# A change to a kernel

A Trainium2 kernel in raw Bass. Each change is traced through the code before it is run; then its result is given, and at the end why.

## The inputs

From the reference program:

~~~python
D_MODEL = 1024
BATCH = 1
SEQ = 256
DEPTH = 1
D_MIX = D_MODEL
D_CONV = D_MIX // 2
CONV_GROUPS = 8
CONV_GROUP_DIM = D_CONV // CONV_GROUPS
CONV_WIDTH = 3
GDN_HEADS = 4
GDN_HEAD_DIM = (D_MIX - D_CONV) // GDN_HEADS
GDN_WIDTH = GDN_HEADS * GDN_HEAD_DIM
GDN_CONV_WIDTH = 4
GDN_CHUNK = 64
D_FF = 2816
NORM_EPS = 1e-6
D_IN_PROJ = 3 * D_CONV + 4 * GDN_WIDTH + 2 * GDN_HEADS
CONV_DIM = 1024
CONV_KERNEL = 31
N_HEADS = 8
QK_NOPE_DIM = 128
QK_ROPE_DIM = 64
V_HEAD_DIM = 128
Q_LORA_RANK = 384
KV_LORA_RANK = 256
ROPE_THETA = 10000.0
Q_BLOCK = 128
D_FF_2 = 4 * D_MODEL
N_BRANCHES = 2
EPS = 1e-6
IN_WIDTHS = (2 * CONV_DIM, Q_LORA_RANK, KV_LORA_RANK, QK_ROPE_DIM, N_BRANCHES * D_MODEL)
IN_DIM = sum(IN_WIDTHS)
IN_SPLIT = tuple(int(v) for v in np.cumsum(IN_WIDTHS)[:-1])
_drawn_inputs = setup_inputs
def setup_inputs(seed=0):
    out = dict(first_inputs(seed))
    for name, value in second_inputs(seed + 1).items():
        if name != "x":
            out[name + "_2"] = value
    return out
def setup_inputs(seed=0):
    import zlib
    import numpy as np
    out = dict(_drawn_inputs(seed))
    spreads = {}
    factors = {'gdn_A_log': 3.783,
     'gdn_dt_bias': 8.0,
     'gdn_out_norm': 3.848,
     'ffn2_norm': 3.378,
     'b_ada_2': 3.886,
     'g_pre_mix_2': 7.503,
     'g_post_mix_2': 8.0,
     'g_pre_mlp_2': 8.0,
     'g_post_mlp_2': 8.0,
     'conv_b_2': 52.902,
     'conv_norm_g_2': 7.974,
     'conv_norm_b_2': 64.0,
     'q_norm_g_2': 8.0,
     'kv_norm_g_2': 8.0}
    for name, (base, spread) in spreads.items():
        noise = np.random.default_rng([zlib.crc32(name.encode()), seed]).standard_normal(out[name].shape)
        drawn = base * np.exp(spread * noise) if base else spread * noise
        out[name] = __import__('jax').numpy.asarray(drawn.astype(out[name].dtype))
    for name, factor in factors.items():
        out[name] = (out[name] * factor).astype(out[name].dtype)
    return out
~~~

## The kernel

This version passes the check below. Parts that the changes do not touch are left out, as marked.

~~~python
from contextlib import ExitStack
import numpy as np
import concourse.bass as bass
from concourse import mybir
F32 = mybir.dt.float32
F32R = mybir.dt.float32r
BF16 = mybir.dt.bfloat16
I32 = mybir.dt.int32
ACT = mybir.ActivationFunctionType
ALU = mybir.AluOpType
AX_X = mybir.AxisListType.X
P = 128
T = 256
D = 1024
KT = D // P
# ... lines 16 to 19 left out
HEADS = 4
DH = 128
CH = 128
UNITS = HEADS * (T // CH)
LEVELS = 7
MIX_COLS = 3592
TAPS = 31
PAD = TAPS - 1
NH = 8
NOPE = 128
ROPE = 64
Q_LAT = 384
# ... lines 32 to 39 stand in the diff
ATT_SCALE = float((NOPE + ROPE) ** -0.5)
SLOTS = 3
SLAB = 2048
ADA_TILES = 6 * KT
ADA_STEPS = ADA_TILES // 2
ADA_MIX = 4
_at = 0
C = {}
for _name, _width in (("ident", P), ("ones", P), ("eps", 1), ("inv_freq", 1), ("qk_scale", 1), ("swap", P),
                      ("causal", 3 * P), ("upper", P), ("levels", LEVELS * P), ("row_of", 64), ("grp_row_of", 32),
                      ("row_sel", 8 * P), ("grp_sel", 4 * P), ("restart", T)):
    C[_name] = _at
# ... lines 52 to 65 left out
STAGE_ROWS = tuple(_rows)
def constants():
    t = np.zeros((P, N_CONST), np.float32)
    p = np.arange(P)
    def put(name, a):
        t[:a.shape[0], C[name]:C[name] + a.shape[1]] = a
    put("ident", np.eye(P))
    put("ones", np.ones((P, P)))
    swap = np.zeros((P, P))
# ... lines 75 to 86 left out
    diag = np.where(p[:, None] >= p[None, :], 0.0, -1e30)
    put("causal", np.concatenate([diag, np.zeros((P, P)), diag], 1))
    row_of = np.zeros((P, 8, 8))
# ... lines 90 to 92 left out
    grp = np.zeros((P, 4, 8))
    sel = np.zeros((8, 4, P))
# ... lines 95 to 101 left out
    rs = np.zeros((8, 8, P))
# ... lines 103 to 105 left out
    restart = np.ones((8, T))
    restart[:, ::CH] = 0
    put("restart", restart)
    freq = 1.0 / np.power(np.float32(10000.0), np.arange(0, ROPE, 2, dtype=np.float32) / np.float32(ROPE)).astype(np.float32)
    put("inv_freq", freq.astype(np.float32)[p % (ROPE // 2)][:, None])
    put("eps", np.full((P, 1), EPS))
    qk = np.ones((8, 1))
# ... lines 113 to 115 left out
def slab_plan():
# ... lines 117 to 126 left out
    plan.extend([("glu", n) for n in range(8)] + [("lat", n) for n in range(3)])
# ... lines 128 to 130 left out
    for phase in ("attn_out", "conv_out", "w_out"):
        plan.extend([(phase, n) for n in range(4)])
# ... lines 133 to 137 left out
SEQUENCES = {
# ... lines 139 to 149 left out
    "resid_ready": (("x_in", 4), ("ffn1_resid", 4), ("mix_resid", 4), ("ffn2_resid", 4), ("x3", 4), ("x4", 4)),
# ... lines 151 to 163 left out
PLAN = slab_plan()
SLAB_OF = {entry: s for s, entry in enumerate(PLAN)}
FIRST = {}
# ... lines 167 to 174 left out
def slab_dmas(s):
    phase, step = PLAN[s]
    if phase == "mix" and step == MIX_AB:
        return 2
    if phase == "lat" and step == 2:
        return 3
    return {"uq": 3, "ukv": 2}.get(phase, 1)
def landed(s):
    return 16 * sum(slab_dmas(n) for n in range(s % SLOTS, s + 1, SLOTS))
def two_pi():
    c1 = 6.28125
    c2 = float((np.float32(2 * np.pi - c1).view(np.uint32) & np.uint32(0xFFFFF000)).view(np.float32))
    return c1, c2, float(np.float32(2 * np.pi - c1 - c2))
# ... lines 188 to 193 left out
    def sync(self):
        self.engine.wait_ge(self.semaphore, self.n)
def slab_floats(s):
    phase, step = PLAN[s]
    if phase == "mix" and step == MIX_AB:
        return KT * P
    if phase == "uq":
        return 3 * 512
    return SLAB
def two_blocks(nc, a):
    with ExitStack() as ctx:
# ... lines 205 to 226 left out
        hid = sb("hid", [P, 4, 2 * T])
# ... lines 228 to 235 left out
        work2 = sb("work2", [P, 13560])
# ... lines 237 to 239 left out
        tap_mem = tiles(pt_mem[:, 6 * P:6 * P + 2 * T], 2)
        ps = [ctx.enter_context(nc.psum_tensor(f"ps{i}", [P, 512], F32)) for i in range(8)]
        def const(name, width, rows=P):
            return con[0:rows, C[name]:C[name] + width]
        ident, ones = const("ident", P), const("ones", P)
        eps = const("eps", 1)
# ... lines 246 to 251 left out
        def pair(ap):
            return ap.rearrange("p (m t) -> p m t", m=2)
        def spread(ap, n):
            return ap.unsqueeze(1).to_broadcast([ap.shape[0], n, ap.shape[1]])
# ... lines 256 to 290 left out
        small = tiles(hid[0:8, :, :].rearrange("p n t -> p (n t)"), 8)
        b_mat = w_sq[:, 0:1024]
        UW = T + PAD
        upad = tiles(w2(KT * UW), KT)
# ... lines 295 to 302 left out
        w_v = w2(2048)
        v = tiles(w_v, 2)
        kr_raw = w2(T)
        kr = w2(T)
        cosines = w2(T)
        sines = w2(T)
        stage = tiles(lt_mat[:, 0:512], 4)
        lat = tiles(w_v[:, 0:5 * T], 5)
        lat_sq = tiles(w_qr[:, 0:5 * T], 5)
        v_sq = tiles(w_v, KT)
        ln_squares = tiles(w_qr, KT)
        upad_out = w_qr.rearrange("p (a n) -> p a n", a=2)
        score = [hid[:, n, 0:3 * P] for n in range(2)]
        prob = [hid[:, 2 + n, 0:3 * P] for n in range(2)]
# ... lines 317 to 320 left out
        def S(name):
            name = SHARED.get(name, (name, 0))[0]
            if name not in named:
                named[name] = sem("s_" + name)
            return named[name]
        def at(name, count):
            return S(name), count + SHARED.get(name, (name, 0))[1]
# ... lines 328 to 330 left out
        taken = sem("taken")
# ... lines 332 to 341 left out
        def _(sp):
# ... lines 343 to 345 left out
            def free(s):
                if not isinstance(s, int) or s >= SLOTS:
                    sp.wait_ge(low_done, s - SLOTS + 1)
            def wide(s, slot_of, w, c0):
                free(s)
                sp.dma_start(slot(slot_of, KT), rows[w][:, :, bass.ds(c0, 256)]).then_inc(slot_loaded[slot_of % SLOTS], 16)
            def deep(s, slot_of, w, step):
                free(s)
                sp.dma_start(slot(slot_of, 2), rows[w][:, bass.ds(step * 2, 2), :]).then_inc(slot_loaded[slot_of % SLOTS], 16)
            def modulation(step):
                if not isinstance(step, int) or step:
                    sp.wait_ge(*at("ada_free", step))
                sp.dma_start(ada_raw[:, :, :], rows["w_ada_2"][:, :, bass.ds(step * 256, 256)]).then_inc(S("ada_loaded"), 16)
            def ffn(name, w_in, w_out, start):
# ... lines 360 to 368 left out
                with sp.Fori(0, FF_STEPS - start) as i:
# ... lines 370 to 376 left out
            sp.dma_start(sq.rearrange("p (a b) t -> p a (b t)", a=2), x_rows).then_inc(S("x_loaded"), 16)
            ffn("ffn1", "ffn1_w_in", "ffn1_w_out", 2)
            for n, c0 in enumerate(MIX_COL):
                s = FIRST["mix"] + n
                if n == MIX_AB:
                    free(s)
                    dst = raw[:, s % SLOTS, 0:KT * P].rearrange("p (k m) -> p k m", k=KT)
                    for m, c in ((0, 3584), (32, 3588)):
                        sp.dma_start(dst[:, :, m:m + HEADS], rows["w_mix_in"][:, :, c:c + HEADS])\
                            .then_inc(slot_loaded[s % SLOTS], 16)
                else:
                    wide(s, s, "w_mix_in", c0)
                if n % 4 == 3:
                    modulation(FF_STEPS - 1 + n // 4)
            modulation(FF_STEPS - 1 + 3)
            for n in range(4):
                wide(FIRST["mix_out"] + n, FIRST["mix_out"] + n, "w_mix_out", 256 * n)
            ffn("ffn2", "ffn2_w_in", "ffn2_w_out", 2)
            uq = rows["w_uq_2"].rearrange("p k (h c) -> p k h c", c=NOPE + ROPE)
            ukv = rows["w_ukv_2"].rearrange("p k (h c) -> p k h c", c=2 * P)
            column = {"gate_b": ("w_in_2", 3776), "gate_a": ("w_in_2", 2752), "attn_out": ("w_attn_out_2", 0),
# ... lines 398 to 406 stand in the diff
                    w, c0 = column[phase]
                    wide(s, s, w, c0 + 256 * n)
                elif phase == "lat" and n < 2:
                    wide(s, s, "w_in_2", gq + 256 * n)
                elif phase == "lat":
                    free(s)
                    for m, c, width in ((0, gq + 512, 128), (128, gq + 640, ROPE), (192, gq + 640, ROPE)):
                        sp.dma_start(slot(s, KT)[:, :, m:m + width], rows["w_in_2"][:, :, c:c + width])\
                            .then_inc(slot_loaded[s % SLOTS], 16)
                elif phase == "uq":
                    free(s)
                    for k in range(3):
                        dst = slot(s, 3)[:, k, :]
                        if n < 2:
                            dst, src = dst.rearrange("p (h c) -> p h c", h=4), uq[:, k, 4 * n:4 * n + 4, 0:NOPE]
                        else:
                            dst, src = dst.rearrange("p (h c) -> p h c", h=NH), uq[:, k, :, NOPE:NOPE + ROPE]
                        sp.dma_start(dst, src).then_inc(slot_loaded[s % SLOTS], 16)
                else:
                    free(s)
                    for k in range(2):
                        dst = slot(s, 2)[:, k, :].rearrange("p (h c) -> p h c", h=NH)
                        sp.dma_start(dst, ukv[:, k, :, n * P:(n + 1) * P]).then_inc(slot_loaded[s % SLOTS], 16)
            s0 = FIRST["mlp_in"]
            wide(s0, s0, "w_mlp_in_2", 0)
            with sp.Fori(0, (MLP_STEPS - 1) // SLOTS) as i:
# ... lines 433 to 437 left out
            for n, (half, tk) in enumerate(OUT_ORDER):
                sp.wait_ge(*at("out_ready", n + 1))
                sp.dma_start(out_rows[:, tk, half * 512:(half + 1) * 512], upad_out[:, tk, half * 512:(half + 1) * 512])\
                    .then_inc(S("stored"), 16)
            sp.wait_ge(*at("stored", 64))
        @block.gpsimd
        def _(pool):
            ps_ = Steps(pool, s_pstep)
# ... lines 446 to 448 left out
            def modulation(step):
                flat = ada_raw[:, :, :].rearrange("p k m -> p (k m)")
                pool.wait_ge(*at("ada_loaded", step * 16 + 16))
                pool.tensor_tensor(ada_raw[:, :, :], ada_raw[:, :, :], c_act[:, :].unsqueeze(2).to_broadcast([P, KT, 256]),
                                   ALU.mult).then_inc(S("ada_part"), 1)
                pool.wait_ge(*at("ada_part", step * 3 + 1))
                pool.tensor_tensor(flat[:, 0:1024], flat[:, 0:1024], flat[:, 1024:2048], ALU.add).then_inc(S("ada_part"), 1)
                pool.wait_ge(*at("ada_part", step * 3 + 2))
                pool.tensor_tensor(flat[:, 0:512], flat[:, 0:512], flat[:, 512:1024], ALU.add).then_inc(S("ada_part"), 1)
                pool.wait_ge(*at("ada_part", step * 3 + 3))
                if not isinstance(step, int) or step:
                    pool.wait_ge(*at("ada_taken", step))
                pool.tensor_tensor(ada_sum[:, :], flat[:, 0:256], flat[:, 256:512], ALU.add).then_inc(S("ada_free"), 1)
            def squares(n, ready, dst):
                for b in range(4):
                    pool.wait_ge(*at(ready, b + 1))
                    pool.tensor_tensor(dst[:, 2 * b:2 * b + 2, :], resid[:, 2 * b:2 * b + 2, :], resid[:, 2 * b:2 * b + 2, :],
# ... lines 466 to 477 left out
            ps_(pool.tensor_tensor(body, body, cc[:, :, :], ALU.mult))
            ps_.sync()
            for k in range(3):
                for t in range(4):
                    dst = cc if k == 0 else g_row
                    ins = pool.tensor_scalar(dst[:, t, :], mpad[:, t, k:k + T], col("conv_short_w", 4 * k + t), 0.0, ALU.mult,
                                             ALU.add)
                ps_(ins)
                ps_.sync()
                if k:
                    ps_(pool.tensor_tensor(cc[:, :, :], cc[:, :, :], g_row[:, :, :], ALU.add))
                    ps_.sync()
            pool.tensor_tensor(cc[:, :, :], cc[:, :, :], cb[:, :, :], ALU.mult).then_inc(S("short_y"), 1)
            pool.wait_ge(*at("short_y", 1))
            pool.tensor_tensor(sq[:, 4:8, :], cc[:, :, :], cc[:, :, :], ALU.mult).then_inc(S("short_sq"), 1)
            modulation(FF_STEPS + 2)
            squares("n3", "mix_resid", sq)
            with pool.Fori(0, FF_STEPS - 1) as i:
                modulation(i + (FF_STEPS - 1 + ADA_MIX))
# ... lines 497 to 502 stand in the diff
                for k in range(TAPS):
                    for n, t in enumerate(group):
                        if k == 0:
                            ins = pool.tensor_scalar(conv[:, t, :], upad[:, t, 0:T], tap(0, t), col("conv_b_2", t), ALU.mult,
                                                     ALU.add)
                        else:
                            ins = pool.tensor_scalar(tap_mem[:, n, :], upad[:, t, k:k + T], tap(k, t), 0.0, ALU.mult, ALU.add)
                    ps_(ins)
                    ps_.sync()
                    if k:
                        ins = pool.tensor_tensor(sums, sums, tap_mem[:, :, :], ALU.add)
                        if k < TAPS - 1:
                            ps_(ins)
                            ps_.sync()
                        else:
                            ins.then_inc(S("long_conv"), 1)
        @block.scalar
        def _(act):
# ... lines 521 to 536 left out
            def root(n, src, dst, width):
                act.wait_ge(*at(n + "_stat", 1))
                act.activation(dst, src, ACT.Sqrt, scale=1.0 / width, bias=eps[0:dst.shape[0], :]).then_inc(S(n + "_std"), 1)
            def ffn(name):
                s0 = FIRST[name + "_gate"]
                def silu(count):
                    act.wait_ge(*at(name + "_gate", count))
                    act.activation(hid[:, 1, :], hid[:, 0, :], ACT.Silu).then_inc(S(name + "_silu"), 1)
                def round_hidden(count):
                    act.wait_ge(*at(name + "_h", count))
                    act.activation(fh[:, :, :], pair(hid[:, 3, :]), ACT.Copy).then_inc(S(name + "_fh"), 1)
# ... lines 548 to 567 left out
            for name, (g, r) in VECS.items():
                src = a[name]
                if name == "conv_short_w" or name == "gdn_conv_w":
                    src = src[0].rearrange("k (t p) -> (k t) p", p=P)
                elif name == "final_norm":
                    src = src.rearrange("(t p) -> t p", p=P)
                elif name == "gdn_out_norm":
                    src = src
                else:
                    src = src.rearrange("a (t p) -> (a t) p", p=P)
                act.dma_start(stage[r:r + src.shape[0], g, :], src).then_inc(S(f"vec{g}_loaded"), 16)
# ... lines 579 to 620 left out
            for n in range(2):
                act.wait_ge(*at("g_spread", n + 1))
                act.activation(g_row[:, 2 * n:2 * n + 2, :], pair(ps[n][:, :]), ACT.Copy).then_inc(S("g_row"), 1)
# ... lines 624 to 638 left out
            for u in range(UNITS):
                dst = k_dec[:, u * P:(u + 1) * P] if u < 4 else k_be[:, (u - 4) * P:(u - 3) * P]
                scale = cols[:, 20 + u:21 + u] if u < 4 else cols[:, 28 + u - 4:29 + u - 4]
                act.activation(dst, ps[2 + u // 4][:, (u % 4) * P:(u % 4 + 1) * P], ACT.Copy, scale=scale)\
# ... lines 643 to 676 left out
            for t in range(KT):
                act.wait_ge(*at("ffn2_resid", t // 2 + 1))
                act.activation(qn[:, t, :], resid[:, t, :], ACT.Square, scale=col("final_norm", t)).then_inc(S("fg_sq"), 1)
            root("f", ps[6][:, 0:T], std[:, :], D)
            act.wait_ge(*at("m2", 1))
            act.activation(kr, kr_raw, ACT.Sqrt, scale=1.0 / D, bias=eps).then_inc(S("g_std"), 1)
            for t in range(KT):
                act.wait_ge(*at("h_f", t + 1))
                act.activation(xh[:, t, :], kn[:, t, :], ACT.Identity, bias=ada[:, t:t + 1]).then_inc(S("h_xh"), 1)
            for n in range(4):
                s = FIRST["glu"] + 2 * n
                cast(s + 3)
                act.wait_ge(taken, s + 2)
                if n:
# ... lines 691 to 696 stand in the diff
                act.wait_ge(taken, s + n + 1)
                bank = ps[4 + n % 2]
                if n < 2:
                    act.activation(lat[:, 2 * n:2 * n + 2, :], pair(bank[:, :]), ACT.Copy).then_inc(S("lat"), 1)
                else:
                    act.activation(lat[:, 4, :], bank[:, 0:T], ACT.Copy).then_inc(S("lat"), 1)
                    act.activation(kr_raw, bank[:, T:2 * T], ACT.Copy).then_inc(S("lat"), 1)
            act.wait_ge(*at("lat", 4))
            act.activation(lat_sq, lat[:, :, :], ACT.Square).then_inc(S("lat_sq"), 1)
            def gate_logits(phase, n, bank):
                s = SLAB_OF[phase, n]
# ... lines 708 to 716 stand in the diff
            act.activation(hid[:, 0, T:2 * T], ps[6][:, T:2 * T], ACT.Sqrt, scale=1.0 / KV_LAT, bias=eps).then_inc(S("lat_std"), 1)
            for t in range(5):
                act.wait_ge(*at("lat_n", 1))
                gain = col("q_norm_g_2", t) if t < 3 else col("kv_norm_g_2", t - 3)
                act.activation(yh[:, t, :], lat[:, t, :], ACT.Copy, scale=gain).then_inc(S("lat_yh"), 1)
            gate_logits("gate_b", 1, ps[4])
            for n in range(3):
                s = FIRST["uq"] + n
                cast(s + 3)
                act.wait_ge(taken, s + 1)
                dst = qn[:, 4 * n:4 * n + 4, :] if n < 2 else qr_raw[:, :, :]
                for b in range(2):
                    act.activation(dst[:, 2 * b:2 * b + 2, :], pair(ps[2 * n + b][:, :]), ACT.Copy).then_inc(S("q"), 1)
# ... lines 730 to 732 left out
            for b, bank in enumerate(KEY_BANKS):
                act.activation(kn[:, 2 * b:2 * b + 2, :], pair(ps[bank][:, :]), ACT.Copy).then_inc(S("k"), 1)
# ... lines 735 to 758 left out
            for h in range(NH + 2):
                if h in GATE_AT_HEAD:
                    gate_logits(*GATE_AT_HEAD[h], ps[6 + GATE_AT_HEAD[h][1] % 2])
# ... lines 762 to 790 left out
            for n in range(4):
                s = FIRST["w_out"] + n
                act.wait_ge(taken, s + 1)
                act.activation(conv[:, 2 * n:2 * n + 2, :], pair(ps[4 + n % 2][:, :]), ACT.Copy).then_inc(S("y"), 1)
# ... lines 795 to 808 left out
            def square(count):
                act.wait_ge(*at("mlp_relu", count))
                act.activation(fh[:, :, :], pair(hid[:, 0, :]), ACT.Square).then_inc(S("mlp_fh"), 1)
# ... lines 812 to 829 left out
            for n in range(4):
                act.activation(v_sq[:, 2 * n:2 * n + 2, :], pair(ps[n][:, :]), ACT.Square).then_inc(S("z_sq"), 1)
# ... lines 832 to 837 left out
        def _(dve):
            st = Steps(dve, s_vstep)
            def sub(s):
                n = slab_floats(s)
                dve.wait_ge(high_done, s + 1)
                dve.tensor_tensor(wl[:, s % SLOTS, 0:n], raw[:, s % SLOTS, 0:n], wh[:, s % SLOTS, 0:n].bitcast(F32),
                                  ALU.subtract).then_inc(low_done, 1)
            def sub_in_loop(s, i, per):
                dve.wait_ge(high_done, i * per + (s + 1))
                dve.tensor_tensor(wl[:, s % SLOTS, :], raw[:, s % SLOTS, :], wh[:, s % SLOTS, :].bitcast(F32),
                                  ALU.subtract).then_inc(low_done, 1)
            def norm_in(n, gain):
                for t in range(KT):
                    dve.wait_ge(*at(n + "_xh", t + 1))
                    dve.scalar_tensor_tensor(xl[:, t, :], resid[:, t, :], col(gain, t), xh[:, t, :].bitcast(F32),
                                             ALU.mult, ALU.subtract).then_inc(S(n + "_xl"), 1)
            def inverse(n, dst, src):
                dve.wait_ge(*at(n + "_std", 1))
                dve.reciprocal(dst, src).then_inc(S(n + "_rstd"), 1)
                dve.wait_ge(*at(n + "_rstd", 1))
            def scaled(dst, bank, r=rstd):
                return dve.tensor_tensor(dst, pair(bank[:, :]), spread(r[:, :], 2), ALU.mult)
            def ffn(name, n):
                s0 = FIRST[name + "_gate"]
                def gate(s, count):
                    dve.wait_ge(taken, s + 1)
                    scaled(pair(hid[:, 0, :]), ps[4]).then_inc(S(name + "_gate"), 1)
                def up(s, count):
                    dve.wait_ge(taken, s + 1)
                    scaled(pair(hid[:, 2, :]), ps[5]).then_inc(S(name + "_up"), 1)
                def hidden(count):
                    dve.wait_ge(*at(name + "_silu", count))
                    dve.wait_ge(*at(name + "_up", count))
                    dve.tensor_tensor(hid[:, 3, :], hid[:, 1, :], hid[:, 2, :], ALU.mult).then_inc(S(name + "_h"), 1)
                def rest(count):
                    dve.wait_ge(*at(name + "_fh", count))
                    dve.tensor_tensor(fl[:, :, :], pair(hid[:, 3, :]), fh[:, :, :].bitcast(F32), ALU.subtract)\
# ... lines 875 to 877 left out
                sub(s0 + 3)
                up(s0 + 1, 1)
                sub(s0 + 4)
# ... lines 881 to 893 left out
                for b in range(4):
                    dve.scalar_tensor_tensor(resid[:, 2 * b:2 * b + 2, :], pair(ps[b][:, :]), 0.5,
                                             resid[:, 2 * b:2 * b + 2, :], ALU.mult, ALU.add).then_inc(S(name + "_resid"), 1)
                if name == "ffn2":
                    sub(s + 3)
            dve.wait_ge(*at("x_turned", 4))
            for b in range(4):
                dve.tensor_copy(resid[:, 2 * b:2 * b + 2, :], pair(ps[4 + b][:, :])).then_inc(S("x_in"), 1)
# ... lines 902 to 906 left out
            for s in range(SLOTS):
                sub(s)
            dve.wait_ge(*at("vec_turned", 2))
            for g in range(1, 4):
                ins = dve.tensor_copy(vec[:, g, 0:STAGE_ROWS[g]], ps[1][:, g * P:g * P + STAGE_ROWS[g]])
            ins.then_inc(S("vec"), 1)
# ... lines 913 to 915 left out
            sub(FIRST["mix"] + 2)
# ... lines 917 to 920 left out
            def evac(n, dst):
                dve.wait_ge(taken, s0 + n + 1)
                scaled(dst, ps[4 + n % 2]).then_inc(S("mix_evac"), 1)
                dve.wait_ge(*at("mix_evac", n + 1))
            for n in range(6):
                evac(n, qkvp[:, 2 * n:2 * n + 2, 3:3 + T])
                for k in range(4):
                    for t in (2 * n, 2 * n + 1):
                        if k == 0:
                            ins = dve.tensor_scalar(qkv[:, t, :], qkvp[:, t, 0:T], col("gdn_conv_w", t), None, ALU.mult)
                        else:
                            ins = dve.scalar_tensor_tensor(qkv[:, t, :], qkvp[:, t, k:k + T], col("gdn_conv_w", 12 * k + t),
                                                           qkv[:, t, :], ALU.mult, ALU.add)
                        if k == 3:
                            ins.then_inc(S("conv4_done"), 1)
                    if k < 3:
                        st(ins)
                        st.sync()
                sub(s0 + n + 3)
# ... lines 940 to 944 left out
            dve.tensor_scalar(small[0:4, 0, :], small[0:4, 0, :], a_log[:, 1:2], None, ALU.add).then_inc(S("mix_evac"), 1)
# ... lines 946 to 949 left out
            dve.tensor_scalar(small[0:8, 7, :], small[0:8, 7, :], const("qk_scale", 1, 8), None, ALU.mult).then_inc(S("qk_row"), 1)
            sub(s0 + MIX_AB + 3)
            dve.wait_ge(*at("ab_exp", 1))
            dve.tensor_scalar(small[0:4, 3, :], small[0:4, 2, :], 1.0, None, ALU.add).then_inc(S("ab_one"), 1)
            evac(7, cc[:, 0:2, :])
            dve.wait_ge(*at("ab_ln", 1))
            st(dve.tensor_scalar(small[0:4, 3, :], small[0:4, 3, :], 1.0, None, ALU.subtract))
# ... lines 957 to 959 left out
            dve.tensor_tensor(small[0:4, 4, :], small[0:4, 4, :], small[0:4, 1, :], ALU.add)
            st(dve.tensor_tensor(small[0:4, 3, :], small[0:4, 3, :], small[0:4, 1, :], ALU.add))
# ... lines 962 to 968 left out
            st(dve.scalar_tensor_tensor(small[0:4, 4, :], small[0:4, 0, :], 0.0, small[0:4, 4, :], ALU.max, ALU.add))
# ... lines 970 to 972 left out
            dve.tensor_tensor_scan(g_cum[0:4, :], const("restart", T, 4), small[0:4, 4, :], 0.0, ALU.mult, ALU.add)\
                .then_inc(S("g_cum"), 1)
            sub(s0 + 7 + 3)
            dve.wait_ge(*at("qk_spread", 4))
            for b in range(4):
                dve.tensor_tensor(qkv[:, 2 * b:2 * b + 2, :], qkv[:, 2 * b:2 * b + 2, :], pair(ps[b][:, :]), ALU.mult)\
                    .then_inc(S("qk_n"), 1)
            evac(8, cc[:, 2:4, :])
            sub(s0 + 8 + 3)
            for b in range(2):
                dve.wait_ge(*at("b_spread", b + 1))
                dve.tensor_tensor(kb[:, 2 * b:2 * b + 2, :], k_n[:, 2 * b:2 * b + 2, :], pair(ps[2 + b][:, :]), ALU.mult)\
# ... lines 985 to 990 left out
            for u in range(UNITS):
                c, h = u // HEADS, u % HEADS
                ins = dve.tensor_scalar(dt_mat[:, u * P:(u + 1) * P], g_row[:, h, c * CH:(c + 1) * CH], cols[:, u:u + 1], 0.0,
                                        ALU.subtract, ALU.min)
            st(ins)
            dve.tensor_tensor(cols[:, 24:28], g_row[:, :, CH - 1], cols[:, 0:4], ALU.subtract).then_inc(S("dt_diff"), 1)
            sub(s0 + 9 + 3)
# ... lines 998 to 1007 left out
            st(dve.tensor_tensor(tiles(dt_mat, UNITS), tiles(dt_mat, UNITS), spread(const("upper", P), UNITS), ALU.mult))
            sub(s0 + 10 + 3)
            st.sync()
            for b in range(2):
                dve.wait_ge(*at("at_mm", b + 1))
                ins = dve.tensor_tensor(at_mat[:, b * 512:(b + 1) * 512], ps[b][:, :], dt_mat[:, b * 512:(b + 1) * 512], ALU.mult)
            ins.then_inc(S("at_done"), 1)
# ... lines 1015 to 1018 left out
            sub(s0 + 11 + 3)
# ... lines 1020 to 1025 left out
            def level(i, last=False):
# ... lines 1027 to 1032 left out
                for b in range(2):
                    for n, m in enumerate((t_mat, tt_mat)):
                        dve.wait_ge(*at("inv_y", i * 4 + (2 * b + n + 1)))
                        dve.tensor_tensor(m[:, b * 512:(b + 1) * 512], m[:, b * 512:(b + 1) * 512], ps[2 + b + 2 * n][:, :],
                                          ALU.subtract).then_inc(S("inv_t"), 1)
            between_halves(con[:, C["levels"]:C["levels"] + P])
            evac(12, cb[:, 2:4, :])
            sub(s0 + 12 + 3)
# ... lines 1041 to 1049 left out
            sub(s0 + 13 + 3)
            for b in range(2):
                dve.wait_ge(*at("short_spread", b + 1))
                bank = ps[(6, 0)[b]]
                for t in (2 * b, 2 * b + 1):
                    ins = dve.scalar_tensor_tensor(cb[:, t, :], cc[:, t, :], col("conv_out_norm", t),
                                                   bank[:, (t % 2) * T:(t % 2 + 1) * T], ALU.mult, ALU.mult)
                ins.then_inc(S("short_out"), 1)
            evac(14, gz[:, 2:4, :])
            sub(s0 + 14 + 3)
            for b in range(2):
                dve.wait_ge(*at("mo_xh", b + 1))
                dve.tensor_tensor(xl[:, 2 * b:2 * b + 2, :], cb[:, 2 * b:2 * b + 2, :], xh[:, 2 * b:2 * b + 2, :].bitcast(F32),
                                  ALU.subtract).then_inc(S("mo_xl"), 1)
            inverse("o", small[0:8, 7, :], small[0:8, 6, :])
            dve.wait_ge(*at("gz_silu", 2))
            for b in range(2):
                dve.wait_ge(*at("o_spread", b + 1))
                st(dve.scalar_tensor_tensor(o_t[:, 2 * b:2 * b + 2, :], o_t[:, 2 * b:2 * b + 2, :], col("gdn_out_norm", 0),
                                            pair(ps[b][:, :]), ALU.mult, ALU.mult))
# ... lines 1070 to 1072 left out
            for b in range(2):
                dve.wait_ge(*at("mo_xh", b + 3))
                dve.tensor_tensor(xl[:, 4 + 2 * b:6 + 2 * b, :], o_t[:, 2 * b:2 * b + 2, :],
                                  xh[:, 4 + 2 * b:6 + 2 * b, :].bitcast(F32), ALU.subtract).then_inc(S("mo_xl"), 1)
            for n in range(4):
                s = FIRST["mix_out"] + n
                dve.wait_ge(taken, s + 1)
                dve.tensor_tensor(resid[:, 2 * n:2 * n + 2, :], pair(ps[4 + n % 2][:, :]), resid[:, 2 * n:2 * n + 2, :],
                                  ALU.add).then_inc(S("mix_resid"), 1)
                sub(s + 3)
# ... lines 1083 to 1085 left out
            dve.wait_ge(*at("ffn2_resid", 4))
            for t in range(KT):
                dve.wait_ge(*at("ffn2_resid", t // 2 + 1))
# ... lines 1089 to 1092 left out
            dve.wait_ge(*at("ada_taken", ADA_STEPS))
            g, r = VECS["b_ada_2"]
            st(dve.tensor_tensor(ada[:, :], ps[7][:, 0:ADA_TILES], vec[:, g, r:r + ADA_TILES], ALU.add))
# ... lines 1096 to 1099 left out
            dve.scalar_tensor_tensor(mods[:, 0, :], ada[:, 8:16], 1.0, vecs("g_pre_mix_2"), ALU.add, ALU.mult)
            dve.tensor_tensor(mods[:, 1, :], ada[:, 16:24], vecs("g_post_mix_2"), ALU.mult)
            dve.scalar_tensor_tensor(mods[:, 2, :], ada[:, 32:40], 1.0, vecs("g_pre_mlp_2"), ALU.add, ALU.mult)
# ... lines 1103 to 1109 left out
            inverse("g", hid[:, 0, 0:T], kr)
            st(dve.tensor_tensor(hid[:, 0, 0:T], hid[:, 0, 0:T], rstd[:, :], ALU.mult))
            st.sync()
            dve.wait_ge(*at("x2_scaled", KT))
            for n in range(KT + 2):
                if n < KT:
                    dve.scalar_tensor_tensor(kn[:, n, :], resid[:, n, :], mods[:, 0, n:n + 1], hid[:, 0, 0:T], ALU.mult,
                                             ALU.mult).then_inc(S("h_f"), 1)
                t = n - 2
                if t < 0:
                    continue
                dve.wait_ge(*at("h_xh", t + 1))
                dve.scalar_tensor_tensor(xl[:, t, :], kn[:, t, :], ada[:, t:t + 1], xh[:, t, :].bitcast(F32), ALU.add,
# ... lines 1123 to 1171 stand in the diff
                        else:
                            ins = dve.scalar_tensor_tensor(conv[:, t, :], upad[:, t, k:k + T], tap(k, t), conv[:, t, :],
# ... lines 1174 to 1179 stand in the diff
            sub(SLAB_OF["gate_b", 0] + 3)
            convolve(2)
            dve.wait_ge(*at("lat_std", 2))
            st(dve.reciprocal(hid[:, 1, :], hid[:, 0, :]))
            st.sync()
            st(dve.tensor_tensor(lat[:, 0:3, :], lat[:, 0:3, :], spread(hid[:, 1, 0:T], 3), ALU.mult))
            dve.tensor_tensor(lat[:, 3:5, :], lat[:, 3:5, :], spread(hid[:, 1, T:2 * T], 2), ALU.mult).then_inc(S("lat_n"), 1)
            dve.wait_ge(*at("lat_n", 1))
            for t in range(5):
                gain = col("q_norm_g_2", t) if t < 3 else col("kv_norm_g_2", t - 3)
                dve.wait_ge(*at("lat_yh", t + 1))
                dve.scalar_tensor_tensor(yl[:, t, :], lat[:, t, :], gain, yh[:, t, :].bitcast(F32), ALU.mult, ALU.subtract)\
                    .then_inc(S("lat_yl"), 1)
            dve.wait_ge(*at("rope_tables", 2))
            dve.wait_ge(*at("kr_swap", 1))
            dve.wait_ge(*at("lat", 4))
            st(dve.tensor_tensor(kr, kr_raw, cosines, ALU.mult))
            st(dve.tensor_tensor(hid[:, 2, 0:T], ps[7][:, 0:T], sines, ALU.mult))
            st.sync()
            dve.tensor_tensor(kr, kr, hid[:, 2, 0:T], ALU.add).then_inc(S("kr"), 1)
            sub(SLAB_OF["gate_b", 1] + 3)
            for n in range(3):
                sub(FIRST["uq"] + n + 3)
                convolve(2)
            sub(FIRST["ukv"] + 3)
            dve.wait_ge(*at("q", 6))
            st(dve.tensor_tensor(qr[:, :, :], qr_raw[:, :, :], spread(cosines, 4), ALU.mult))
            for b in range(2):
                dve.wait_ge(*at("q_swap", b + 1))
                st(dve.tensor_tensor(pair(hid[:, 2 + b, :]), pair(ps[2 + b][:, :]), spread(sines, 2), ALU.mult))
            st.sync()
            dve.tensor_tensor(qr[:, :, :], qr[:, :, :], tiles(hid[:, 2:4, :].rearrange("p a t -> p (a t)"), 4), ALU.add)\
                .then_inc(S("qr"), 1)
            sub(FIRST["ukv"] + 4)
            def attn_max(h):
                c = 8 * (h % 2)
                dve.wait_ge(*at("att_s", h + 1))
                st(dve.tensor_tensor(score[h % 2], ps[h % 2][:, 0:3 * P], const("causal", 3 * P), ALU.add))
# ... lines 1218 to 1231 left out
            def attn_rest(h):
                dve.wait_ge(*at("o_yh", h + 1))
                dve.tensor_tensor(yl[:, h, :], ps[4 + h % 2][:, 0:T], yh[:, h, :].bitcast(F32), ALU.subtract)\
                    .then_inc(S("o_yl"), 1)
            def centre():
                dve.wait_ge(*at("ln_mean", 1))
                st(dve.tensor_scalar(rstd[:, :], ps[0][:, 0:T], 1.0 / D, None, ALU.mult))
                st.sync()
                for b in range(4):
                    dve.tensor_tensor(conv[:, 2 * b:2 * b + 2, :], conv[:, 2 * b:2 * b + 2, :], spread(rstd[:, :], 2),
                                      ALU.subtract).then_inc(S("ln_cen"), 1)
            attn_max(0)
            for h in range(NH + 3):
                if h + 1 < NH:
                    attn_max(h + 1)
                if h < NH:
                    attn_norm(h)
# ... lines 1249 to 1257 stand in the diff
                    centre()
                if h in GATE_AT_HEAD:
                    sub(SLAB_OF[GATE_AT_HEAD[h]] + 3)
            def mix_b(n):
                dve.wait_ge(taken, FIRST["attn_out"] + n + 1)
                dve.wait_ge(*at("gates", 2))
                dve.tensor_tensor(kn[:, 2 * n:2 * n + 2, :], pair(ps[4 + n % 2][:, :]), gate_mem["gate_b"][:, 2 * n:2 * n + 2, :],
                                  ALU.mult).then_inc(S("mixed_b"), 1)
            s = FIRST["attn_out"]
            mix_b(0)
            sub(s + 3)
# ... lines 1269 to 1274 left out
            sub(s + 4)
            mix_b(2)
            for t in range(KT):
                dve.wait_ge(*at("c_xh", t + 1))
                dve.tensor_tensor(xl[:, t, :], conv[:, t, :], xh[:, t, :].bitcast(F32), ALU.subtract).then_inc(S("c_xl"), 1)
                if t == 3:
                    sub(s + 5)
                if t == 5:
                    mix_b(3)
            sub(s + 6)
            def low_mixed(n):
                dve.wait_ge(*at("w_yh", n + 1))
                dve.tensor_tensor(yl[:, 2 * n:2 * n + 2, :], kn[:, 2 * n:2 * n + 2, :], yh[:, 2 * n:2 * n + 2, :].bitcast(F32),
                                  ALU.subtract).then_inc(S("w_yl"), 1)
            for n in range(4):
                s = FIRST["conv_out"] + n
                dve.wait_ge(taken, s + 1)
                st(dve.tensor_tensor(pair(hid[:, n, :]), pair(ps[4 + n % 2][:, :]), gate_mem["gate_a"][:, 2 * n:2 * n + 2, :],
# ... lines 1293 to 1295 left out
                dve.tensor_tensor(kn[:, 2 * n:2 * n + 2, :], kn[:, 2 * n:2 * n + 2, :], pair(hid[:, n, :]), ALU.add)\
                    .then_inc(S("mixed"), 1)
                if n < 3:
                    sub(s + 3)
                dve.wait_ge(*at("mixed", n + 1))
                low_mixed(n)
            sub(FIRST["conv_out"] + 3 + 3)
            for n in range(3):
                sub(FIRST["w_out"] + n + 3)
            def add_normed(tag, src, gain):
                for b in range(4):
                    for t in (2 * b, 2 * b + 1):
                        ins = dve.scalar_tensor_tensor(qn[:, t, :], src(t), mods[:, gain, t:t + 1], rstd[:, :], ALU.mult, ALU.mult)
                    st(ins)
                    st.sync()
                    dve.tensor_tensor(resid[:, 2 * b:2 * b + 2, :], resid[:, 2 * b:2 * b + 2, :], qn[:, 2 * b:2 * b + 2, :],
                                      ALU.add).then_inc(S(tag), 1)
# ... lines 1313 to 1316 left out
            for n in range(KT + 2):
# ... lines 1318 to 1324 left out
                dve.scalar_tensor_tensor(xl[:, t, :], qn[:, t, :], ada[:, 24 + t:25 + t], xh[:, t, :].bitcast(F32), ALU.add,
                                         ALU.subtract).then_inc(S("h2_xl"), 1)
            sub(FIRST["w_out"] + 3 + 3)
            s0 = FIRST["mlp_in"]
            def relu(s):
                dve.wait_ge(taken, s + 1)
                dve.tensor_scalar(hid[:, 0, :], ps[4][:, :], 0.0, None, ALU.max).then_inc(S("mlp_relu"), 1)
            def rest(count):
                dve.wait_ge(*at("mlp_relu", count))
                dve.tensor_tensor(hid[:, 1, :], hid[:, 0, :], hid[:, 0, :], ALU.mult).then_inc(S("mlp_sq"), 1)
                dve.wait_ge(*at("mlp_sq", count))
                dve.wait_ge(*at("mlp_fh", count))
                dve.tensor_tensor(fl[:, :, :], pair(hid[:, 1, :]), fh[:, :, :].bitcast(F32), ALU.subtract)\
                    .then_inc(S("mlp_fl"), 1)
            relu(s0)
            sub(s0 + 3)
# ... lines 1341 to 1348 left out
            for k in range(MLP_STEPS - SLOTS, MLP_STEPS):
                s = s0 + 2 * k - 1
                relu(s)
                if s + 3 < N_SLABS:
                    sub(s + 3)
                rest(k + 1)
                if s + 4 < N_SLABS:
                    sub(s + 4)
# ... lines 1357 to 1359 left out
        def _(pe):
# ... lines 1361 to 1387 left out
            def column_sums(n, src, k_tiles, out, ready, signal=True, by_pair=False):
                pe.wait_ge(*at(*ready))
                for k in range(k_tiles):
                    if by_pair and k % 2 == 0 and k:
                        pe.wait_ge(*at(ready[0], ready[1] + k // 2))
                    mm = pe.matmul(out, ones, src(k), start=(k == 0), stop=(k == k_tiles - 1), skip_group_check=True)
# ... lines 1394 to 1397 left out
            def modulate(step):
                pe.wait_ge(*at("ada_free", step + 1))
                for m in range(2):
                    mm = pe.matmul(ps[7][:, bass.ds(step * 2 + m, 1)], ada_sum[:, m * P:(m + 1) * P], ones[:, 0:1], start=True,
                                   stop=True, skip_group_check=True)
                mm.then_inc(S("ada_taken"), 1)
# ... lines 1404 to 1455 left out
            def row_sums(n, name, tile_of, count, bank, ready):
                pe.wait_ge(*at(*ready))
                sel = const(name, 8 * count).rearrange("p (t r) -> p t r", r=8)
# ... lines 1459 to 1462 left out
            def spread_rows(n, name, src, count, k_rows, banks):
                sel = const(name, P * count, k_rows).rearrange("p (t m) -> p t m", m=P)
                for t in range(count):
                    mm = pe.matmul(ps[banks[t // 2]][:, (t % 2) * T:(t % 2 + 1) * T], sel[:, t, :], src,
# ... lines 1467 to 1478 left out
            def turn_units(name, src):
                for u in range(UNITS):
                    mm = pe.transpose(unit(ps[2 + u // 4], u % 4), chan(src, u), ident)
# ... lines 1482 to 1495 left out
            for q, src in enumerate((g_cum, beta_row)):
                for c in range(2):
                    pe.transpose(ps[6][:, 8 * q + 4 * c:8 * q + 4 * c + 4], src[0:4, c * CH:(c + 1) * CH], ident[0:4, 0:4])\
# ... lines 1499 to 1571 left out
            for n in range(4):
                s = FIRST["glu"] + 2 * n
                if n >= 2:
                    pe.wait_ge(*at("glu", n - 1))
                wide(s, ps[4 + 2 * (n % 2)], xh, xl, "h_xl" if n == 0 else None, one)
                wide(s + 1, ps[5 + 2 * (n % 2)], xh, xl)
            s = FIRST["lat"]
            pe.wait_ge(*at("glu", 3))
            for n in range(3):
                if n == 2:
                    pe.wait_ge(*at("lat", 1))
                wide(s + n, ps[4 + n % 2], xh, xl)
            pe.wait_ge(*at("lat", 2))
            wide(SLAB_OF["gate_b", 0], ps[5], xh, xl)
            pe.wait_ge(*at("glu", 4))
# ... lines 1587 to 1592 left out
            pe.wait_ge(*at("lat", 4))
# ... lines 1594 to 1625 left out
            for b in range(2):
                pe.matmul(pair(ps[2 + b][:, :]), swap, qr_raw[:, 2 * b:2 * b + 2, :], start=True, stop=True).then_inc(S("q_swap"), 1)
# ... lines 1628 to 1748 left out
~~~

## The check

Each version is built for the chip and then run in the instruction-level simulator with its race detector on. The run must end, and the outputs must be finite and agree with the reference within bounds. A version can fail by a data race, a semaphore race, a deadlock, NaN or inf, wrong values, a read of memory that it has not written, or a refusal by the build. The simulator fills memory that was never written with NaN and refuses most reads of bytes that still belong to an earlier tile.

## Change 1, to the kernel above

~~~diff
--- before.py
+++ after.py
@@ -32,8 +32,8 @@
 KV_LAT = 256
 D_MLP = 4096
 MLP_STEPS = D_MLP // 256
-POOL_TILES = ((0, 1), (2, 3))
-DVE_TILES = (4, 5, 6, 7)
+POOL_TILES = ((0, 1), (6, 7))
+DVE_TILES = ((2, 3), (4, 5))
 GATE_AT_HEAD = {0: ("gate_b", 2), 1: ("gate_b", 3), 2: ("gate_a", 0), 4: ("gate_a", 1), 6: ("gate_a", 2), 8: ("gate_a", 3)}
 N_VEC_0 = 8
 N_VEC = 21
@@ -398,9 +398,6 @@
                       "conv_out": ("w_conv_out_2", 0), "w_out": ("w_out_2", 0)}
             for s in range(FIRST["glu"], FIRST["mlp_in"]):
                 phase, n = PLAN[s]
-                if (phase, n) == ("lat", 0):
-                    sp.wait_ge(*at("ffn2_resid", 4))
-                    sp.dma_start(cosines.bitcast(I32), a["positions_2"].to_broadcast([P, T])).then_inc(S("pos_loaded"), 16)
                 if phase == "glu":
                     wide(s, s, "w_in_2", 1024 * (n % 2) + 256 * (n // 2))
                 elif phase in column:
@@ -497,6 +494,34 @@
             squares("f", "ffn2_resid", kn)
             pool.wait_ge(*at("ffn2_resid", 4))
             pool.memset(upad[:, :, 0:PAD], 0.0).then_inc(S("upads"), 1)
+            pool.dma_start(cosines.bitcast(I32), a["positions_2"].to_broadcast([P, T])).then_inc(S("pos_loaded"), 16)
+            c1, c2, c3 = two_pi()
+            magic = 12582912.0
+            lim = 3.1415925
+            ang, turns, part = tap_mem[:, 0, :], tap_mem[:, 1, :], w_v[:, 0:T]
+            def step(ins):
+                ps_(ins)
+                ps_.sync()
+            pool.wait_ge(*at("pos_loaded", 16))
+            pool.wait_ge(*at("ada_taken", ADA_STEPS))
+            step(pool.tensor_copy(ang, cosines.bitcast(I32)))
+            step(pool.tensor_scalar(ang, ang, const("inv_freq", 1), 0.0, ALU.mult, ALU.add))
+            for dst, quarter, shift in ((sines, 0.0, 0.0), (cosines, 0.25, float(np.float32(np.pi / 2)))):
+                step(pool.tensor_scalar(turns, ang, float(np.float32(1 / (2 * np.pi))), quarter, ALU.mult, ALU.add))
+                step(pool.tensor_scalar(turns, turns, magic, 0.0, ALU.add, ALU.add))
+                step(pool.tensor_scalar(turns, turns, -magic, 0.0, ALU.add, ALU.add))
+                src = ang
+                for c in (c1, c2, c3):
+                    step(pool.tensor_scalar(part, turns, -c, 0.0, ALU.mult, ALU.add))
+                    step(pool.tensor_tensor(dst, part, src, ALU.add))
+                    src = dst
+                step(pool.tensor_scalar(dst, dst, shift, lim, ALU.add, ALU.min))
+                ins = pool.tensor_scalar(dst, dst, -lim, 0.0, ALU.max, ALU.add)
+                if quarter:
+                    ins.then_inc(S("angles"), 1)
+                else:
+                    step(ins)
+            pool.wait_ge(*at("angles", 1))
             for group in POOL_TILES:
                 pool.wait_ge(*at("glu", group[-1] // 2 + 1))
                 sums = conv[:, group[0]:group[-1] + 1, :]
@@ -691,6 +716,9 @@
                     act.wait_ge(*at("glu", n))
                 act.activation(hid[:, 0, :], ps[5 + 2 * (n % 2)][:, :], ACT.Sigmoid).then_inc(S("glu_sig"), 1)
                 cast(s + 4)
+            act.wait_ge(*at("angles", 1))
+            act.activation(sines, sines, ACT.Sin).then_inc(S("rope_tables"), 1)
+            act.activation(cosines, cosines, ACT.Sin).then_inc(S("rope_tables"), 1)
             s = FIRST["lat"]
             for n in range(3):
                 cast(s + n + 3)
@@ -708,9 +736,6 @@
                 cast(s + 3)
                 act.wait_ge(taken, s + 1)
                 act.activation(gate_mem[phase][:, 2 * n:2 * n + 2, :], pair(bank[:, :]), ACT.Copy).then_inc(S("logits"), 1)
-            act.wait_ge(*at("angles", 1))
-            act.activation(sines, sines, ACT.Sin).then_inc(S("rope_tables"), 1)
-            act.activation(cosines, cosines, ACT.Sin).then_inc(S("rope_tables"), 1)
             gate_logits("gate_b", 0, ps[5])
             act.wait_ge(*at("lat_stat", 1))
             act.activation(hid[:, 0, 0:T], ps[6][:, 0:T], ACT.Sqrt, scale=1.0 / Q_LAT, bias=eps).then_inc(S("lat_std"), 1)
@@ -1123,49 +1148,11 @@
                                          ALU.subtract).then_inc(S("h_xl"), 1)
             st(dve.tensor_tensor(resid[:, :, :], resid[:, :, :], spread(rstd[:, :], KT), ALU.mult))
             dve.wait_ge(*at("upads", 1))
-            for n in range(4):
-                s = FIRST["glu"] + 2 * n
-                sub(s + 3)
-                dve.wait_ge(*at("glu_sig", n + 1))
-                dve.tensor_tensor(upad[:, 2 * n:2 * n + 2, PAD:PAD + T], pair(ps[4 + 2 * (n % 2)][:, :]), pair(hid[:, 0, :]), ALU.mult)\
-                    .then_inc(S("glu"), 1)
-                sub(s + 4)
-            dve.wait_ge(*at("glu", 4))
-            dve.wait_ge(*at("pos_loaded", 16))
-            c1, c2, c3 = two_pi()
-            magic = 12582912.0
-            lim = 3.1415925
-            ang, turns = hid[:, 1, 0:T], hid[:, 1, T:2 * T]
-            st(dve.tensor_copy(ang, cosines.bitcast(I32)))
-            st.sync()
-            st(dve.tensor_scalar(ang, ang, const("inv_freq", 1), None, ALU.mult))
-            st.sync()
-            for dst, quarter, shift in ((sines, 0.0, 0.0), (cosines, 0.25, float(np.float32(np.pi / 2)))):
-                st(dve.tensor_scalar(turns, ang, float(np.float32(1 / (2 * np.pi))), quarter, ALU.mult, ALU.add))
-                st.sync()
-                st(dve.tensor_scalar(turns, turns, magic, None, ALU.add))
-                st.sync()
-                st(dve.tensor_scalar(turns, turns, magic, None, ALU.subtract))
-                st.sync()
-                src = ang
-                for c in (c1, c2, c3):
-                    st(dve.scalar_tensor_tensor(dst, turns, -c, src, ALU.mult, ALU.add))
-                    st.sync()
-                    src = dst
-                st(dve.tensor_scalar(dst, dst, shift, lim, ALU.add, ALU.min))
-                st.sync()
-                ins = dve.tensor_scalar(dst, dst, -lim, None, ALU.max)
-                if quarter:
-                    ins.then_inc(S("angles"), 1)
-                else:
-                    st(ins)
-            taps_left = list(range(TAPS))
+            taps_left = [(group, k) for group in DVE_TILES for k in range(TAPS)]
             def convolve(n):
-                for _ in range(n):
-                    if not taps_left:
-                        return
-                    k = taps_left.pop(0)
-                    for t in DVE_TILES:
+                for _ in range(min(n, len(taps_left))):
+                    group, k = taps_left.pop(0)
+                    for t in group:
                         if k == 0:
                             ins = dve.tensor_scalar(conv[:, t, :], upad[:, t, 0:T], tap(0, t), col("conv_b_2", t),
                                                     ALU.mult, ALU.add)
@@ -1174,6 +1161,17 @@
                                                            ALU.mult, ALU.add)
                     st(ins)
                     st.sync()
+            for n in range(4):
+                s = FIRST["glu"] + 2 * n
+                sub(s + 3)
+                dve.wait_ge(*at("glu_sig", n + 1))
+                dve.tensor_tensor(upad[:, 2 * n:2 * n + 2, PAD:PAD + T], pair(ps[4 + 2 * (n % 2)][:, :]), pair(hid[:, 0, :]),
+                                  ALU.mult).then_inc(S("glu"), 1)
+                if n >= 2:
+                    dve.wait_ge(*at("glu", n))
+                    convolve(3)
+                sub(s + 4)
+            dve.wait_ge(*at("glu", 4))
             for n in range(3):
                 sub(FIRST["lat"] + n + 3)
                 convolve(2)
@@ -1249,9 +1247,9 @@
                 if h >= 3:
                     attn_rest(h - 3)
                 if h < NH - 1:
-                    convolve(2)
+                    convolve(5 if h in GATE_AT_HEAD else 7)
                 if h == NH - 1:
-                    convolve(TAPS)
+                    convolve(2 * TAPS)
                     dve.wait_ge(*at("long_conv", len(POOL_TILES)))
                     dve.tensor_copy(att_col[:, 0:1], att_col[:, 0:1]).then_inc(S("conv_done"), 1)
                 if h == NH + 1:
~~~

### Trace

1. The diff, hunk by hunk.
- Constants: `POOL_TILES` becomes (0,1),(6,7); `DVE_TILES` becomes the pairs (2,3),(4,5).
- SP: the `positions_2` DMA into `cosines` goes, with its `ffn2_resid` 4 wait.
- Pool: issues that DMA, then builds angles in `tap_mem[:, 0]`, `tap_mem[:, 1]`, `w_v[:, 0:T]`, `sines`, `cosines`; it increments `pos_loaded` and `angles`.
- ACT: both Sin calls and the `angles` wait move ahead of the `lat` loop.
- DVE: the angle code goes, `taps_left` holds (group, k), the GLU loop follows `convolve` and calls `convolve(3)` at n = 2, 3.
- DVE in attention: 5 or 7 taps per head, then `convolve(2 * TAPS)`.

2. The moved DMA. Could it overwrite first-block bytes under `cosines`? SP used to wait for `ffn2_resid` 4; Pool executes `pool.wait_ge(*at("ffn2_resid", 4))` just above the memset, hence before the DMA is issued. The condition is the same. The data is int32 in and int32 out, with no cast and no transpose, so the Pool queue is legal. Readiness is checked by `pool.wait_ge(*at("pos_loaded", 16))` at the full 16, which is what the Trainium skill's DMA page demands for landed data.

3. Scratch `ang` and `turns` in `tap_mem`. They lie in `pt_mem` columns 768 to 1279. The former first write of `tap_mem` followed a `glu` wait; the new one follows `ffn2_resid` 4 and `ada_taken` 24. The modulation buffers could be neighbours in that memory: `ada_taken` 24 means that PE has read every `ada_sum`, and each of those followed `ada_free`, so Pool's reads of `ada_raw` are over too. The layout of `pt_mem` is left out. The attention use of it comes later and already had to live beside the Pool's taps.

4. Scratch `part` in `w_v[:, 0:T]`. `lat` is `w_v[:, 0:5 * T]`, so `lat[:, 0, :]` is the same bytes. ACT writes `lat` in its `lat` loop. Could that meet Pool's last read of `part`? ACT now executes `act.wait_ge(*at("angles", 1))` before that loop. The increment sits on the last cosine operation, issued after every operation that read `part` was stepped and synced. The moved Sin wait is exactly the line that separates the two.

5. Same-engine ordering on Pool. The GPSIMD page says consecutive Pool instructions are no barrier between the cores. Each operation goes through `step`, which increments and waits. First pass: copy to `ang`, sync; scale, sync; `turns` three times, each synced; `part`, sync; `sines = part + ang`, sync; twice more with `src = sines`; shift and min, sync; max, sync. Second pass: the same into `cosines`, whose integers were consumed by the first copy; the last operation increments `angles` to 1 and Pool waits for it before the convolution reuses `tap_mem`.

6. Values. The fused DVE form became a product and a sum. `turns` is a small integer; c1 = 6.28125 has few mantissa bits, and c2 has its low 12 bits cleared, so both products are exact for such turns; c3's product rounds at a negligible size. Adding `-magic` equals subtracting it. The quarter turn and the π/2 shift are retained, and the clamp to ±3.1415925 is the same. Second operations of `add 0.0` change nothing relevant. All operands are SBUF fp32 apart from the int32 copy, and a [P,1] scalar was already used by Pool in its taps.

7. ACT's lost ordering. `angles` formerly came from DVE after `glu` 4, so ACT inherited that DVE had finished reading `hid[:, 0, :]`. Now Pool raises it. ACT next writes `hid[:, 0, 0:T]` at `lat_std`. Is DVE's fourth GLU read, n = 3, ordered before it? ACT first passes `gate_logits("gate_b", 0, ps[5])`, which waits for `taken` of the slab after the three `lat` slabs. That product uses the low part made by `sub(FIRST["lat"] + 0 + 3)`, which DVE issues after `dve.wait_ge(*at("glu", 4))`. The order is carried by another route. The writes of `gate_mem` and `hid[:, 0, T:]` follow the same `taken` wait.

8. Tables' readers. `rope_tables` still receives two increments, and DVE still waits for 2 before using `sines` and `cosines`. Removed DVE waits are `pos_loaded` 16 and the internal syncs; DVE no longer touches those integers. `hid[:, 1, :]` loses its angle scratch, and the later `reciprocal` writes it afresh.

9. The shared-semaphore map. `at` adds an offset from `SHARED`, built from `SEQUENCES`, most of which is left out. If `angles`, `rope_tables` or `pos_loaded` shares a counter with names formerly ordered around it, the moves would disturb counts. The printed row, `resid_ready`, holds none of them. This stays an unseen risk, without a printed line behind it.

10. GLU loop and early taps. n = 0 and 1: write tiles 0,1 and 2,3. n = 2: write tiles 4,5, then `glu` 2 is awaited and k = 0..2 of group (2,3) read `upad[:, 2:4]`, complete at `glu` 2. n = 3: `glu` 3 awaited, k = 3..5. Group (4,5) starts at entry 31, long after `glu` 4. The zero padding is covered by `upads` 1. `sub(s + 4)` now follows three taps, which wait only for DVE's own steps, so no cycle forms with ACT's `cast` or PE.

11. Counts. There are 2 × 31 = 62 entries. GLU 6; `lat` 6, total 12; gate 2, total 14; `uq` 6, total 20. Heads 0,1,2,4,6 give 25, heads 3 and 5 give 14, total 59. Head 7 takes the last 3 through `min(n, len(taps_left))`.

12. Tile ownership. Pool writes conv 0,1 after `glu` 1 and 6,7 after `glu` 4 (6,7 gives 7 // 2 + 1 = 4). DVE writes 2 to 5. No tile is shared or missed. `long_conv` reaches 2 = `len(POOL_TILES)`, and DVE raises `conv_done` only after that wait and its own synced taps.

13. Progress. Pool's new waits need the position DMA and PE's 24 modulations; DVE already needed those before `h_f`. ACT then needs Pool, and Pool needs nothing from ACT's later code. No cycle.

14. Weighing. No certain fault emerges. The riskiest access is Pool's `part` over `lat[:, 0, :]`, closed by ACT's `angles` wait before the `lat` loop; the lost `glu` 4 order closes through `taken`. The remaining doubt is unseen aliasing and semaphore sharing. The forecast is that the version passes.

Verdict before the run: it passes the check (chance of passing: 77 in 100).

### Result

The version passed the check.

## Why change 1 passed

A near version failed with a data race:

~~~text
RaceCondition: Single-core race (core 0)
WRITE(work2) without proper synchronization with prior op READ(work2) which is Pool instruction #163, but this WRITE is only synchronized with Pool instructions through #140.
Prior Instruction I-597 :  PL TensorTensor wait:S[pool_step]>=27 out=[dt.float32@work2_set+13040:[[13560, 128], [1, 256]]] in=[dt.float32@work2_set+10480:[[13560, 128], [1, 256]], dt.float32@work2_set+13040:[[13560, 128], [1, 256]]] op=AluOpType.add  update:S[pool_step]++1
[cut]
~~~

From that version to this one:

~~~diff
--- before.py
+++ after.py
@@ -717,4 +717,7 @@
                 act.activation(hid[:, 0, :], ps[5 + 2 * (n % 2)][:, :], ACT.Sigmoid).then_inc(S("glu_sig"), 1)
                 cast(s + 4)
+            act.wait_ge(*at("angles", 1))
+            act.activation(sines, sines, ACT.Sin).then_inc(S("rope_tables"), 1)
+            act.activation(cosines, cosines, ACT.Sin).then_inc(S("rope_tables"), 1)
             s = FIRST["lat"]
             for n in range(3):
@@ -734,7 +737,4 @@
                 act.wait_ge(taken, s + 1)
                 act.activation(gate_mem[phase][:, 2 * n:2 * n + 2, :], pair(bank[:, :]), ACT.Copy).then_inc(S("logits"), 1)
-            act.wait_ge(*at("angles", 1))
-            act.activation(sines, sines, ACT.Sin).then_inc(S("rope_tables"), 1)
-            act.activation(cosines, cosines, ACT.Sin).then_inc(S("rope_tables"), 1)
             gate_logits("gate_b", 0, ps[5])
             act.wait_ge(*at("lat_stat", 1))
~~~

The easiest place to break is Pool's scratch `part`, declared as `w_v[:, 0:T]`. It occupies the same bytes as `lat[:, 0, :]`, because `lat` is `tiles(w_v[:, 0:5 * T], 5)`. ACT fills `lat` in its `lat` loop.

In the near version `act.wait_ge(*at("angles", 1))` stood after that loop. The message names a Pool add that reads work2 at 10480 and 13040 and writes 13040. From 10480, `w_v` (2048), `kr_raw` (256) and `kr` (256) lead to 13040, which is `cosines`. The instruction is therefore the second or third `step(pool.tensor_tensor(dst, part, src, ALU.add))` of the cosine pass, where `src` is `dst`. The conflicting write was ordered only through Pool #140, not #163. The writer is cut from the message; likely it is ACT's first copy into `lat[:, 0:2, :]`.

This version waits for `angles` before the loop. The increment sits on the last cosine operation, and every earlier read of `part` was followed by `ps_.sync()`. Reaching 1 therefore means that those reads have completed. The deciding rule comes from the message, which demands synchronization between accesses to shared bytes; the overlap comes from the code. The pass settles nothing about the chip.

The trace in hindsight. The forecast was right. Step 4 decided it: it found `part` over `lat[:, 0, :]` and the `angles` wait that separates them, which the near run confirms.

Step 13 is false in "DVE already needed those before `h_f`". Only `ada_taken` 24 was needed there; the removed `dve.wait_ge(*at("pos_loaded", 16))` stood after `glu` 4. The conclusion survives, since Pool's angle work needs no `glu`.

Recounted and right: 62 taps, 20 before attention, 59 after head 6, 3 at head 7.

Step 9 rested on the left-out `SEQUENCES` rows, and step 3 on the left-out layout of `pt_mem`. The pass settles both doubts for this checker.

To carry over. When work moves to another engine and takes scratch inside a larger buffer, find the next writer of those bytes and check that its wait for the last scratch read stands before the write, not merely before the use of the result.
